# A change to a kernel

A Trainium2 kernel in raw Bass. Each change is traced through the code before it is run; then its result is given, and at the end why.

## The inputs

From the reference program:

~~~python
D_MODEL = 2048
BATCH = 1
SEQ = 256
DEPTH = 1
MEM_LEN = 256
EPS = 1e-6
GN_EPS = 1e-5
ROPE_THETA = 10000.0
HEAD_DIM = 64
ATT_Q_HEADS = 16
ATT_KV_HEADS = 2
ATT_WIDTH = ATT_Q_HEADS * HEAD_DIM
WINDOW = 128
BLOCK = 128
RET_HEADS = 4
RET_HEAD_DIM = 256
RET_WIDTH = RET_HEADS * RET_HEAD_DIM
RET_CHUNK = 128
MIX_WIDTH = ATT_WIDTH + RET_WIDTH
ATT_KV_WIDTH = ATT_KV_HEADS * HEAD_DIM
IN_COLS = ATT_WIDTH + 2 * ATT_KV_WIDTH + 4 * RET_WIDTH
XATT_HEADS = 4
XATT_HEAD_DIM = 128
XATT_WIDTH = XATT_HEADS * XATT_HEAD_DIM
PEER_HEADS = 8
PEER_N_KEYS = 128
PEER_N_EXPERTS = PEER_N_KEYS * PEER_N_KEYS
PEER_QUERY_DIM = 256
PEER_HALF_DIM = PEER_QUERY_DIM // 2
PEER_TOPK = 16
PEER_TOKEN_BLOCK = 128
kernel_name = "hymba_swa_retnet_peer_hybrid"
_drawn_inputs = setup_inputs
def setup_inputs(seed: int = 0) -> dict:
    key = jax.random.key(seed)
    ks = jax.random.split(key, 24)
    nrm = jax.random.normal
    f32 = jnp.float32
    def gain(k, n):
        return 1.0 + 0.02 * nrm(k, (DEPTH, n), f32)
    x = nrm(ks[0], (BATCH, SEQ, D_MODEL), f32)
    mem = nrm(ks[1], (BATCH, MEM_LEN, D_MODEL), f32)
    offsets = jax.random.randint(ks[2], (BATCH, 1), 0, 4096, dtype=jnp.int32)
    positions = offsets + jnp.arange(SEQ, dtype=jnp.int32)[None, :]
    return {
        "x": x,
        "mem": mem,
        "positions": positions,
        "mix_norm_gain": gain(ks[3], D_MODEL),
        "w_in": nrm(ks[4], (DEPTH, D_MODEL, IN_COLS), f32) * D_MODEL ** -0.5,
        "att_sinks": nrm(ks[5], (DEPTH, ATT_Q_HEADS), f32),
        "att_out_gain": gain(ks[6], ATT_WIDTH),
        "ret_out_gain": gain(ks[7], RET_WIDTH),
        "w_out": nrm(ks[8], (DEPTH, MIX_WIDTH, D_MODEL), f32) * MIX_WIDTH ** -0.5,
        "cross_norm_gain": gain(ks[9], D_MODEL),
        "mem_norm_gain": gain(ks[10], D_MODEL),
        "w_xq": nrm(ks[11], (DEPTH, D_MODEL, XATT_WIDTH), f32) * D_MODEL ** -0.5,
        "w_xk": nrm(ks[12], (DEPTH, D_MODEL, XATT_WIDTH), f32) * D_MODEL ** -0.5,
        "w_xv": nrm(ks[13], (DEPTH, D_MODEL, XATT_WIDTH), f32) * D_MODEL ** -0.5,
        "w_xo": nrm(ks[14], (DEPTH, XATT_WIDTH, D_MODEL), f32) * XATT_WIDTH ** -0.5,
        "ffn_norm_gain": gain(ks[15], D_MODEL),
        "w_peer_q": nrm(ks[16], (DEPTH, D_MODEL, PEER_HEADS * PEER_QUERY_DIM), f32) * D_MODEL ** -0.5,
        "peer_sub_keys": nrm(ks[17], (DEPTH, PEER_HEADS, 2, PEER_N_KEYS, PEER_HALF_DIM), f32) * PEER_HALF_DIM ** -0.5,
        "peer_u": nrm(ks[18], (DEPTH, PEER_N_EXPERTS, D_MODEL), f32) * D_MODEL ** -0.5,
        "peer_v": nrm(ks[19], (DEPTH, PEER_N_EXPERTS, D_MODEL), f32) * (PEER_HEADS * PEER_TOPK) ** -0.5,
        "final_norm_gain": 1.0 + 0.02 * nrm(ks[20], (D_MODEL,), f32),
    }
def setup_inputs(seed=0):
    import zlib
    import numpy as np
    out = dict(_drawn_inputs(seed))
    spreads = {}
    factors = {'att_sinks': 8.0,
     'att_out_gain': 4.74,
     'ret_out_gain': 8.0,
     'cross_norm_gain': 8.0,
     'mem_norm_gain': 8.0,
     'ffn_norm_gain': 52.975,
     'final_norm_gain': 8.286}
    for name, (base, spread) in spreads.items():
        noise = np.random.default_rng([zlib.crc32(name.encode()), seed]).standard_normal(out[name].shape)
        drawn = base * np.exp(spread * noise) if base else spread * noise
        out[name] = __import__('jax').numpy.asarray(drawn.astype(out[name].dtype))
    for name, factor in factors.items():
        out[name] = (out[name] * factor).astype(out[name].dtype)
    return out
~~~

## The kernel

This version passes the check below. Parts that the changes do not touch are left out, as marked.

~~~python
from contextlib import ExitStack
import concourse.bass as bass
# ... lines 3 to 8 stand in the diff
ACT = mybir.ActivationFunctionType
AX = mybir.AxisListType.X
P = 128
T = 256
TB = T // P
D = 2048
# ... lines 15 to 17 left out
HD, QH, KVH = 64, 16, 2
RH, RD = 4, 256
XH, XD = 4, 128
PH, NK, TOPK = 8, 128, 16
HP = 2 * PH
QA, KA, VA = 0, 1024, 1152
# ... lines 24 to 26 left out
RAW = 4
SPL = 3
BODY = 12
# ... lines 30 to 34 left out
FRONT = W_PQ + 32
U0 = FRONT
V0 = U0 + 2 * NK
# ... lines 38 to 45 stand in the diff
Y_AT = TB * IN_COLS
GN_AT = Y_AT + TB * D
QAT_AT = GN_AT + D
KT_AT = QAT_AT + 8 * T
P_AT = KT_AT + 2 * T
# ... lines 51 to 55 left out
MASK_AT = DEC_AT + 512
# ... lines 57 to 60 left out
IT_AT = KRT_AT + 2 * 512
# ... lines 62 to 76 stand in the diff
PI = 3.14159250
def hymba_layer(nc, x, mem, pos, gains, out_gains, w_front, w_u, w_v, sub_keys, sinks,
                ident_d, iota_d, mask_d, decay_d, zx_d, inv_d, x2_dram, out):
    ctx = ExitStack()
    with ctx:
        def sb(name, shape, dt=F32):
            return ctx.enter_context(nc.sbuf_tensor(name, shape, dt))
        def sem(name):
            return ctx.enter_context(nc.semaphore(name))
        big = sb("big", [P, BIG])
# ... lines 87 to 103 stand in the diff
        def at(off, *dims):
            n = 1
            for d in dims:
                n *= d
            v = big[:, off:off + n]
            if len(dims) == 2:
                v = v.rearrange("p (a b) -> p a b", a=dims[0])
            if len(dims) == 3:
                v = v.rearrange("p (a b c) -> p a b c", a=dims[0], b=dims[1])
# ... lines 113 to 118 stand in the diff
        KT = at(KT_AT, KVH, T)
        PR = at(P_AT, 1024)
# ... lines 121 to 125 left out
        MASK = at(MASK_AT, 2, P)
# ... lines 127 to 142 left out
        PX = at(PX_AT, XH * TB, T)
        PXT = at(PXT_AT, XH, TB, T)
        QPT = at(QPT_AT, HP, T)
        SK = at(SK_AT, HP, NK)
        S = at(S_AT, TB * PH, 2 * NK)
        W = at(0, NK, T)
# ... lines 149 to 154 stand in the diff
                                                            sem("x2_out"), sem("x2_in"), sem("out_done"))
        squares, var_ready, root_ready, normed = sem("squares"), sem("var_ready"), sem("root_ready"), sem("normed")
        xT_ready, xh_ready, xl_ready = sem("xT_ready"), sem("xh_ready"), sem("xl_ready")
        angles, sincos = sem("angles"), sem("sincos")
        tile_out = sem("tile_out")
        roped_a, qk_T, qk_copied = sem("roped_a"), sem("qk_T"), sem("qk_copied")
        scores, scores_read, exp_in, exp_out = sem("scores"), sem("scores_read"), sem("exp_in"), sem("exp_out")
        p_T, p_copied, o_ready, o_out = sem("p_T"), sem("p_copied"), sem("o_ready"), sem("o_out")
        roped, r_T, r_copied, inner, inner_out = sem("roped"), sem("r_T"), sem("r_copied"), sem("inner"), sem("inner_out")
        kz_ready, state, state_out = sem("kz_ready"), sem("state"), sem("state_out")
        ret_o, ret_o_out, ret_cross = sem("ret_o"), sem("ret_o_out"), sem("ret_cross")
        gate_ready, y_ready = sem("gate_ready"), sem("y_ready")
        x_scores, x_max, x_exp, x_prob, x_pT, x_pT_out, x_oT = (sem("x_scores"), sem("x_max"), sem("x_exp"), sem("x_prob"),
                                                               sem("x_pT"), sem("x_pT_out"), sem("x_oT"))
        x3_ready = sem("x3_ready")
# ... lines 170 to 193 stand in the diff
            for j in range(RAW, BODY):
                load(0, j, w_front[j])
            with sp.Fori(1, FRONT // BODY) as i:
                for j in range(BODY):
                    load(i * BODY, j, w_front[i * BODY + j])
            with sp.Fori(0, 2 * NK // BODY) as i:
                for j in range(BODY):
                    load(i * BODY + U0, j, w_u[i * BODY + j])
# ... lines 202 to 219 stand in the diff
                             (SINK, sinks.partition_broadcast(P))):
                pool.dma_start(dst, src).then_inc(const_in, 16)
            def rest_of(n0, j):
# ... lines 223 to 255 stand in the diff
            def square_sum(src, col):
                nc.scalar.activation(SQ, src, ACT.Square, accum_out=stats[:, col:col + 1]).then_inc(squares, 1)
# ... lines 258 to 262 left out
            def high(j, n0=0):
                act.wait_ge(raw_in[j % RAW], (n0 + (j // RAW * RAW + RAW)) * (16 // RAW))
                if not (isinstance(n0, int) and n0 + j < SPL):
                    act.wait_ge(used, n0 + (j - SPL + 1))
                nc.scalar.activation(whi[:, j % SPL, :], raw[:, j % RAW, :], ACT.Copy).then_inc(hi_done, 1)
# ... lines 268 to 284 left out
            act.wait_ge(used, W_IN)
            transposed_high(1)
            def exps(b):
                act.wait_ge(exp_in, b + 1)
# ... lines 289 to 304 stand in the diff
            for tb in range(TB):
                nc.scalar.activation(H[:, tb, GR:GR + 1024], H[:, tb, GR:GR + 1024], ACT.Silu).then_inc(gate_ready, 1)
# ... lines 307 to 339 left out
            for b in range(8):
                act.wait_ge(xT_ready, 8 * 4 + b + 1)
                nc.scalar.activation(xh[:, 2 * b:2 * b + 2, :],
                                     ps[:, b, :].rearrange("p (a b) -> p a b", a=2), ACT.Copy).then_inc(xh_ready, 1)
            for j in range(W_PQ, U0):
                high(j)
# ... lines 346 to 352 stand in the diff
                    gelu(0, j // 2 - 2)
            def body(i):
# ... lines 355 to 394 stand in the diff
                                     accum_out=stats[:, tb:tb + 1]).then_inc(squares, 1)
            root(5, 2)
        @block.vector
        def _(dve):
            n = [0]
            def step(ins):
                n[0] += 1
                ins.then_inc(dve_step, 1)
                dve.wait_ge(dve_step, n[0])
# ... lines 404 to 415 left out
            def norm_rows(src, gain, col):
                for tb in range(TB):
                    nc.vector.scalar_tensor_tensor(Y[:, tb, :], src[:, tb, :], stats[:, 160 + col + tb:161 + col + tb],
                                                   gain, ALU.mult, ALU.mult).then_inc(normed, 1)
            def transposed_low(first_count):
                for b in range(8):
                    dve.wait_ge(xh_ready, first_count + b + 1)
                    nc.vector.tensor_tensor(xl[:, 2 * b:2 * b + 2, :],
                                            ps[:, b, :].rearrange("p (a b) -> p a b", a=2),
# ... lines 425 to 430 stand in the diff
                step(nc.vector.tensor_scalar(ANG[:, 2, tb * 160:(tb + 1) * 160], INV, POSF[:, tb:tb + 1], None, ALU.mult))
# ... lines 432 to 453 left out
            def in_tile(t):
                c0, w = IN_TILES[t]
# ... lines 456 to 474 left out
            def rope_a(_):
# ... lines 476 to 478 left out
                for tb in range(TB):
                    for g in range(KVH):
                        src = H[:, tb, KA + g * HD:KA + (g + 1) * HD].unsqueeze(1).broadcast_to([P, 2, HD])
# ... lines 482 to 489 left out
            def softmax_in(b):
# ... lines 491 to 493 left out
                src = ps[:, 4:6, :].rearrange("p a b -> p (a b)")[:, 0:m * w].rearrange("p (a b) -> p a b", a=m)
# ... lines 495 to 539 left out
            def kz_rows(r):
                if r >= 2:
                    dve.wait_ge(state, r - 1)
                nc.vector.tensor_scalar(KZ[:, r % 2, :], H[:, 0, KR + r * RD:KR + (r + 1) * RD], ZX[:, 0, r:r + 1],
                                        None, ALU.mult).then_inc(kz_ready, 1)
            def state_copy(r):
# ... lines 546 to 551 stand in the diff
            do = {"tile": in_tile, "rope_a": rope_a, "qk": qk_copies, "sin": softmax_in, "ssum": softmax_sum,
# ... lines 553 to 586 left out
            for t in range(4):
                dve.wait_ge(used, W_OUT + 8 * t + 8)
                b = 2 * (t % 2)
                ins = nc.vector.tensor_tensor(X1[:, :, 512 * t:512 * t + 512], ps[:, b:b + 2, :],
# ... lines 591 to 610 left out
            for t in range(4):
                dve.wait_ge(used, W_XO + 2 * t + 2)
                b = 2 * (t % 2)
                dst = X1[:, :, 512 * t:512 * t + 512]
# ... lines 615 to 620 left out
            for t in range(4):
                dve.wait_ge(used, W_PQ + 8 * t + 8)
                b = 4 * (t % 2)
                nc.vector.tensor_copy(QPT[:, 4 * t:4 * t + 4, :], ps[:, b:b + 4, 0:T]).then_inc(tile_out, 1)
            for tb in range(TB):
                dve.wait_ge(key_scores, tb + 1)
# ... lines 627 to 632 stand in the diff
                v = at(o, *dims)
# ... lines 634 to 642 left out
            cand, cand2, top = small(TOPK * TOPK), small(TOPK * TOPK), small(TOPK)
# ... lines 644 to 650 stand in the diff
                def tick(ins):
# ... lines 652 to 682 left out
                dve.sem_clear(topk)
            top1 = stats[:, 0:16]
            step(nc.vector.tensor_copy(top1.unsqueeze(2), GE[:, :, 0:1]))
            nc.vector.tensor_tensor(GE, GE, top1.unsqueeze(2).broadcast_to([P, 16, TOPK]), ALU.subtract).then_inc(top_ready, 1)
            dve.wait_ge(top_exp, 1)
            step(nc.vector.reduce_sum(top1, GE, AX))
# ... lines 689 to 731 stand in the diff
                nc.vector.tensor_tensor(x2_back[:, tb, :], ps[:, 4 * tb:4 * tb + 4, :].rearrange("p a b -> p (a b)"),
                                        x2_back[:, tb, :], ALU.add).then_inc(x3_ready, 1)
            variances(2, 10)
            inverse_root(5, 2, EPS)
# ... lines 736 to 742 stand in the diff
                pe.wait_ge(normed if k != 2 else y_ready, {0: 2, 1: 4, 2: 1, 3: 6, 4: 8}[k])
                for b in range(8):
                    for c in range(2):
# ... lines 746 to 752 stand in the diff
                nc.tensor.matmul(out_ap, sh, ml, start=False, stop=False)
                return nc.tensor.matmul(out_ap, sl, mh, start=False, stop=stop)
            def rows_piece(n, c0, width, last_chunk, banks):
                pe.wait_ge(lo_done, n + 1)
                s = n % SPL
                for tb in range(TB):
                    for c in range(PW // width):
                        m = c0 + c
                        t = slice(tb * P, (tb + 1) * P)
                        cols = slice(c * width, (c + 1) * width)
# ... lines 763 to 765 left out
            def cols_piece(n, c0, last_chunk, banks):
                pe.wait_ge(lo_done, n + 1)
                s = n % SPL
                for c in range(2):
                    for b in range(4):
                        m = c0 + c
                        cols = slice(c * 512 + b * P, c * 512 + (b + 1) * P)
# ... lines 773 to 785 left out
            def qk_transposes(g):
                if g == 0:
                    pe.wait_ge(roped_a, 4)
# ... lines 789 to 802 stand in the diff
# ... lines 803 to 812 left out
            def p_transposes(b):
# ... lines 814 to 816 left out
                if b:
# ... lines 818 to 824 stand in the diff
# ... lines 825 to 832 left out
            def r_transposes(r):
# ... lines 834 to 838 left out
                for k, c0 in ((0, QR), (1, KR)):
# ... lines 840 to 846 stand in the diff
                if r == 0:
                    pe.wait_ge(o_out, len(BATCH))
                else:
                    pe.wait_ge(ret_o_out, r)
# ... lines 851 to 908 left out
            for h in range(XH):
# ... lines 910 to 916 stand in the diff
                for mb in range(TB):
                    ins = nc.tensor.matmul(ps[:, 4 + h, 0:T], VX[:, mb, h * XD:(h + 1) * XD], PXT[:, h, mb, :],
# ... lines 919 to 936 left out
            for tb in range(TB):
                for hp in range(HP):
# ... lines 939 to 997 stand in the diff
                        t = slice(tb * P, (tb + 1) * P)
                        cols = slice(c * 512, (c + 1) * 512)
# ... lines 1000 to 1006 stand in the diff
                for j in range(BODY):
                    v_piece(i * BODY, i * CHUNKS_PER_BODY, j)
# ... lines 1009 to 1015 left out
def _half(t, h):
    return TILE_END[t] - 8 + 4 * h + 3
PE_POINTS = {_half(3, 0): [("qk", 0)], _half(3, 1): [("qk", 1), ("s", 0)]}
for _b in range(7):
    _steps = ([("o", _b - 1)] if _b else []) + ([("s", _b + 1)] if _b < 5 else []) + ([("pt", _b)] if _b < 6 else [])
    PE_POINTS[_half(4 + _b // 2, _b % 2)] = _steps
PE_POINTS[_half(7, 1)] = [("rt", 0)]
# ... lines 1023 to 1034 stand in the diff
        DVE_ORDER.append(("ssum", _b))
    if _b:
# ... lines 1037 to 1041 left out
    if _b in (1, 3):
# ... lines 1043 to 1048 left out
for _r in range(4):
    DVE_ORDER += ([("cross", _r - 1)] if _r else []) + [("dec", _r), ("st", _r)] + \
# ... lines 1051 to 1057 stand in the diff
    return w.reshape(k, per, P, width).transpose(0, 2, 1, 3).reshape(k, P, PW)
# ... lines 1059 to 1101 left out
~~~

## The check

Each version is built for the chip and then run in the instruction-level simulator with its race detector on. The run must end, and the outputs must be finite and agree with the reference within bounds. A version can fail by a data race, a semaphore race, a deadlock, NaN or inf, wrong values, a read of memory that it has not written, or a refusal by the build. The simulator fills memory that was never written with NaN and refuses most reads of bytes that still belong to an earlier tile.

## Change 1, to the kernel above

~~~diff
--- before.py
+++ after.py
@@ -3,6 +3,7 @@
 from concourse import mybir
 F32 = mybir.dt.float32
 F32R = mybir.dt.float32r
+BF16 = mybir.dt.bfloat16
 I32 = mybir.dt.int32
 U32 = mybir.dt.uint32
 ALU = mybir.AluOpType
@@ -38,8 +39,13 @@
 END = V0 + 2 * NK
 assert FRONT % BODY == 0
 IN_TILES = [(0, 512), (512, 512), (1024, 256)] + [(QR + 512 * n, 512) for n in range(8)]
-PART1 = 72
 CHUNKS_PER_BODY = BODY // 2
+C_TABLES, C_GATE = 54, 60
+C_ONES = C_GATE - 2
+TOK_PAIRS = T // 2
+ACT_BANKS = 3
+POOL_END = V0 + 8
+assert POOL_END == V0 + BODY - RAW and POOL_END % BODY == 0 and CHUNKS_PER_BODY % ACT_BANKS == 0
 BIG = NK * T
 H_AT = 0
 MEM_AT, X_AT = 0, 4096
@@ -62,15 +68,17 @@
 ST_AT = IT_AT + RH * 256
 KZ_AT = ST_AT + 2 * 512
 SMALL_AT = KZ_AT + 2 * 256
-assert SMALL_AT + 1024 <= BIG
+IDENT_AT = BIG - P
+IOTA_AT = IDENT_AT - P
+assert SMALL_AT + 64 <= IOTA_AT
 X1_AT, FG_AT, QXT_AT = 0, 4096, 8192
 XR_AT = QRT_AT
 PX_AT, PXT_AT = QAT_AT, KT_AT
-QPT_AT = 19456
+C_FREE = 76
+QPT_AT = C_FREE * T
 SK_AT = QPT_AT + HP * T
 S_AT = SK_AT + HP * P
 TK_AT = S_AT + TB * HP * P
-assert QPT_AT >= (PART1 + 2) * T and TK_AT + 3000 <= BIG
 C1 = 6.28125
 C2 = 0.00193500518798828125
 C3 = 3.0199159819567e-07
@@ -87,17 +95,18 @@
         raw = sb("raw", [P, RAW, PW])
         whi = sb("whi", [P, SPL, PW], F32R)
         wlo = sb("wlo", [P, SPL, PW], F32R)
-        ident = sb("ident", [P, P])
-        iota = sb("iota", [P, P])
-        table = sb("table", [P, 3, T])
-        stats = sb("stats", [P, 256])
+        iota = sb("iota", [P, P], BF16)
+        i1_table = sb("i1_table", [P, T])
+        table = sb("table", [P, 4, T], BF16)
+        hot2_row = sb("hot2_row", [P, 2, P], BF16)
+        hot1_rows = sb("hot1_rows", [P, 2, 2, 3, P], BF16)
+        stats = sb("stats", [P, 240])
         first = ExitStack()
         xh = first.enter_context(nc.sbuf_tensor("xh", [P, DC, T], F32R))
         xl = first.enter_context(nc.sbuf_tensor("xl", [P, DC, T], F32R))
         first.close()
         x2_back = sb("x2_back", [P, TB, D])
-        onehots = sb("onehots", [P, 2 * 2 * 4 * P])
-        pick = sb("pick", [P, 2, 4])
+        last_gain = sb("last_gain", [P, D])
         gate_hi = sb("gate_hi", [P, 2, T], F32R)
         gate_lo = sb("gate_lo", [P, 2, T], F32R)
         ps = ctx.enter_context(nc.psum_tensor("ps", [P, 8, 512], F32))
@@ -113,6 +122,8 @@
             if len(dims) == 4:
                 v = v.rearrange("p (a b c d) -> p a b c d", a=dims[0], b=dims[1], c=dims[2])
             return v
+        ident = at(IDENT_AT, P)
+        TK_IOTA = at(IOTA_AT, P)
         H = at(H_AT, TB, IN_COLS)
         Y = at(Y_AT, TB, D)
         QAT = at(QAT_AT, 8, T)
@@ -149,6 +160,7 @@
         raw_in = [sem(f"raw_in{i}") for i in range(RAW)]
         hi_done = sem("hi_done")
         lo_done = sem("lo_done")
+        lo_v_done = sem("lo_v_done")
         used = sem("used")
         mem_in, x_in, ident_in, gain_in = sem("mem_in"), sem("x_in"), sem("ident_in"), [sem(f"gain_in{i}") for i in range(6)]
         const_in, xr_in, keys_in, x2_out, x2_in, out_done = (sem("const_in"), sem("xr_in"), sem("keys_in"),
@@ -170,24 +182,19 @@
         key_scores, key_scores_out = sem("key_scores"), sem("key_scores_out")
         topk, top_ready, top_exp, gates_ready, table_T, table_out = (sem("topk"), sem("top_ready"), sem("top_exp"),
                                                                     sem("gates_ready"), sem("table_T"), sem("table_out"))
-        gelu_done = sem("gelu_done")
-        buffer_free = sem("buffer_free")
-        picked, hot1, hot2, gate_mat, gated = sem("picked"), sem("hot1"), sem("hot2"), sem("gate_mat"), sem("gated")
+        gelu_done, act_taken = sem("gelu_done"), sem("act_taken")
+        hot1, hot2, gate_mat, gated = sem("hot1"), sem("hot2"), sem("gate_mat"), sem("gated")
         ghi_done, glo_done = sem("ghi_done"), sem("glo_done")
         dve_step, act_step = sem("dve_step"), sem("act_step")
         y_out = sem("y_out")
         block = ctx.enter_context(nc.Block())
-        def hot_a(q):
-            return onehots[:, q * 1024:q * 1024 + 512].rearrange("p (a b) -> p a b", a=4)
-        def hot_b(q):
-            return onehots[:, q * 1024 + 512:q * 1024 + 1024].rearrange("p (a b) -> p a b", a=4)
         u_flat = w_u.rearrange("n p c -> (n p) c")
         f_flat = w_front.rearrange("n p c -> (n p) c")
         v_half = w_v.rearrange("(a b) (h c) -> b h a c", b=NK, h=2)
         @block.sync
         def _(sp):
-            def load(n0, j, source):
-                sp.wait_ge(lo_done, n0 + (j - RAW + 1))
+            def load(n0, j, source, split=lo_done):
+                sp.wait_ge(split, n0 + (j - RAW + 1))
                 sp.dma_start(raw[:, j % RAW, :], source).then_inc(raw_in[j % RAW], 16)
             for j in range(RAW):
                 sp.dma_start(raw[:, j, :], w_front[j]).then_inc(raw_in[j], 16)
@@ -202,18 +209,20 @@
             rest = 2 * NK // BODY * BODY
             for j in range(rest, 2 * NK):
                 load(U0, j, w_u[j])
-            with sp.Fori(0, 2 * NK // BODY) as i:
-                for j in range(BODY):
-                    load(i * BODY + V0, j, v_half[i * CHUNKS_PER_BODY + j // 2, j % 2])
+            for j in range(BODY):
+                load(V0, j, v_half[j // 2, j % 2])
+            with sp.Fori(1, 2 * NK // BODY) as i:
+                for j in range(BODY):
+                    load(i * BODY + (V0 - POOL_END), j, v_half[i * CHUNKS_PER_BODY + j // 2, j % 2], lo_v_done)
             for j in range(rest, 2 * NK):
-                load(V0, j, v_half[j // 2, j % 2])
+                load(V0 - POOL_END, j, v_half[j // 2, j % 2], lo_v_done)
             for tb in range(TB):
                 sp.wait_ge(y_out, tb + 1)
                 sp.dma_start(out[0, tb * P:(tb + 1) * P, :], x2_back[:, tb, :]).then_inc(out_done, 16)
             sp.wait_ge(out_done, 32)
         @block.gpsimd
         def _(pool):
-            for dst, src in ((iota[:, :], iota_d), (MASK, mask_d.rearrange("p (a b) -> p a b", a=2)),
+            for dst, src in ((TK_IOTA, iota_d), (MASK, mask_d.rearrange("p (a b) -> p a b", a=2)),
                              (DEC, decay_d.rearrange("p (a b) -> p a b", a=RH)),
                              (ZX, zx_d.rearrange("p (a b) -> p a b", a=2)),
                              (INV, inv_d.partition_broadcast(P)), (POSI, pos),
@@ -223,33 +232,14 @@
                 pool.wait_ge(hi_done, n0 + (j + 1))
                 nc.gpsimd.tensor_tensor(wlo[:, j % SPL, :], raw[:, j % RAW, :], whi[:, j % SPL, :],
                                         ALU.subtract).then_inc(lo_done, 1)
-            with pool.Fori(0, V0 // BODY) as i:
+            with pool.Fori(0, POOL_END // BODY) as i:
                 for j in range(BODY):
                     rest_of(i * BODY, j)
-            for j in range(V0 // BODY * BODY, V0):
-                rest_of(0, j)
-            def hot_i2(g, q, first_use):
-                nc.gpsimd.tensor_copy(pick[:, q, :], table[:, 1, bass.ds(g * 4, 4)]).then_inc(picked, 1)
-                if not first_use:
-                    pool.wait_ge(gate_mat, g - 1)
-                    pool.sem_inc(buffer_free, 1)
-                pool.wait_ge(picked, 1)
-                for m in range(4):
-                    ins = nc.gpsimd.tensor_scalar(hot_b(q)[:, m, :], iota[:, :], pick[:, q, m:m + 1], None, ALU.is_equal)
-                ins.then_inc(hot2, 1)
-                pool.sem_clear(picked)
-            pool.wait_ge(table_out, 1)
-            pool.wait_ge(used, V0)
-            for q in range(2):
-                hot_i2(q, q, True)
-            with pool.Fori(1, T // 8) as i:
-                for q in range(2):
-                    hot_i2(i * 2 + q, q, False)
         @block.scalar
         def _(act):
             steps = [0]
             act.dma_start(at(MEM_AT, TB, D), mem[0].rearrange("(b p) d -> p b d", p=P)).then_inc(mem_in, 16)
-            act.dma_start(ident[:, :], ident_d).then_inc(ident_in, 16)
+            act.dma_start(ident, ident_d).then_inc(ident_in, 16)
             act.dma_start(at(X_AT, TB, D), x[0].rearrange("(b p) d -> p b d", p=P)).then_inc(x_in, 16)
             act.dma_start(at(GN_AT, D), gains[0:1, :].partition_broadcast(P)).then_inc(gain_in[0], 16)
             act.dma_start(at(QRT_AT, D), gains[1:2, :].partition_broadcast(P)).then_inc(gain_in[1], 16)
@@ -289,16 +279,10 @@
                 n, k = BATCH[b][3] - BATCH[b][2], BATCH[b][4]
                 nc.scalar.activation(PR[:, 0:n * k], PR[:, 0:n * k], ACT.Exp)
                 nc.scalar.activation(stats[:, 128:128 + n], stats[:, 144:144 + n], ACT.Exp).then_inc(exp_out, 1)
-            def inner_rows(r):
-                act.wait_ge(ret_o, r + 1)
-                nc.scalar.activation(Y[:, :, 1024 + r * RD:1024 + (r + 1) * RD],
-                                     ps[:, 6, :].rearrange("p (a b) -> p a b", a=TB), ACT.Copy).then_inc(ret_o_out, 1)
             for j in range(W_IN, W_OUT):
                 high(j)
-                for what, k in ACT_POINTS.get(j, ()):
-                    (exps if what == "exp" else inner_rows)(k)
-            for k in ACT_LAST:
-                inner_rows(k)
+                for b in ACT_POINTS.get(j, ()):
+                    exps(b)
             act.wait_ge(roped, 6)
             act.dma_start(at(GN_AT, D), out_gains.partition_broadcast(P)).then_inc(gain_in[5], 16)
             act.wait_ge(tile_out, 2 + len(IN_TILES))
@@ -346,7 +330,10 @@
             act.wait_ge(x2_out, 16)
             act.wait_ge(xl_ready, 34)
             def gelu(k0, c):
-                nc.scalar.activation(W[:, k0 + c, :], ps[:, c % 2, 0:T], ACT.Gelu).then_inc(gelu_done, 1)
+                nc.scalar.activation(W[:, k0 + c, :], ps[:, c % ACT_BANKS, 0:T], ACT.Gelu).then_inc(act_taken, 1)
+            def gelu_in_place(c):
+                a = ps[:, c % ACT_BANKS, 0:T]
+                nc.scalar.activation(a, a, ACT.Gelu).then_inc(gelu_done, 1)
             for j in range(BODY):
                 high(j, U0)
                 if j % 2 == 0 and j >= 4:
@@ -355,40 +342,56 @@
                 for j in range(BODY):
                     high(j, i * BODY + U0)
                     if j % 2 == 0:
-                        gelu(i * CHUNKS_PER_BODY - 2, j // 2)
-            with act.Fori(1, PART1 // CHUNKS_PER_BODY) as i:
+                        gelu(i * CHUNKS_PER_BODY - ACT_BANKS, j // 2 - 2 + ACT_BANKS)
+            with act.Fori(1, C_TABLES // CHUNKS_PER_BODY) as i:
                 body(i)
             act.wait_ge(top_ready, 1)
             GE = at(TK_AT, TB * PH, TOPK)
             nc.scalar.activation(GE, GE, ACT.Exp).then_inc(top_exp, 1)
-            act.wait_ge(table_out, 1)
-            with act.Fori(PART1 // CHUNKS_PER_BODY, NK // CHUNKS_PER_BODY) as i:
+            with act.Fori(C_TABLES // CHUNKS_PER_BODY, C_GATE // CHUNKS_PER_BODY) as i:
                 body(i)
-            tail = NK // CHUNKS_PER_BODY * CHUNKS_PER_BODY
-            for j in range(2 * tail, 2 * NK):
+            with act.Fori(C_GATE // CHUNKS_PER_BODY, NK // CHUNKS_PER_BODY) as i:
+                for j in range(BODY):
+                    high(j, i * BODY + U0)
+                    if j % 2 == 0:
+                        gelu_in_place(j // 2 - 2 + ACT_BANKS)
+            for j in range(NK // CHUNKS_PER_BODY * BODY, 2 * NK):
                 high(j, U0)
                 if j % 2 == 0:
-                    gelu(0, j // 2 - 2)
-            for k in range(NK - 2, NK):
-                act.wait_ge(used, U0 + 2 * k + 2)
-                gelu(0, k)
+                    gelu_in_place(j // 2 - 2)
+            def high_v(n0, j):
+                act.wait_ge(raw_in[j % RAW], (n0 + (j // RAW * RAW + RAW + V0 // RAW * RAW)) * (16 // RAW))
+                act.wait_ge(used, n0 + (V0 + j - SPL + 1))
+                nc.scalar.activation(whi[:, (V0 + j) % SPL, :], raw[:, j % RAW, :], ACT.Copy).then_inc(hi_done, 1)
+            def gated_high(k0, k):
+                nc.scalar.activation(gate_hi[:, k % 2, :], W[:, k0 + k, :], ACT.Copy).then_inc(ghi_done, 1)
+            assert V0 % RAW == 0
+            high_v(0, 0)
+            gelu_in_place(NK - 2)
+            high_v(0, 1)
+            high_v(0, 2)
+            gelu_in_place(NK - 1)
             act.wait_ge(used, V0)
+            act.wait_ge(gated, TOK_PAIRS)
+            act.wait_ge(act_taken, NK)
+            gated_high(0, 0)
+            gated_high(0, 1)
             act.dma_start(x2_back[:, :, :], x2_dram.rearrange("(b p) d -> p b d", p=P)).then_inc(x2_in, 16)
-            def v_body(n0, k0, js):
-                for j in js:
-                    act.wait_ge(raw_in[j % RAW], (n0 + (j // RAW * RAW + RAW + V0 // RAW * RAW)) * (16 // RAW))
-                    act.wait_ge(used, n0 + (V0 + j - SPL + 1))
-                    nc.scalar.activation(whi[:, (V0 + j) % SPL, :], raw[:, j % RAW, :], ACT.Copy).then_inc(hi_done, 1)
+            act.dma_start(last_gain[:, :], gains[4:5, :].partition_broadcast(P)).then_inc(gain_in[4], 16)
+            for j in range(3, BODY):
+                high_v(0, j)
+                if j % 2 == 0:
+                    gated_high(0, j // 2)
+            with act.Fori(1, 2 * NK // BODY) as i:
+                for j in range(BODY):
+                    high_v(i * BODY, j)
                     if j % 2 == 0:
-                        nc.scalar.activation(gate_hi[:, j // 2 % 2, :], W[:, k0 + j // 2, :], ACT.Copy).then_inc(ghi_done, 1)
-            assert V0 % RAW == 0
-            act.wait_ge(gated, T // 4)
-            with act.Fori(0, 2 * NK // BODY) as i:
-                v_body(i * BODY, i * CHUNKS_PER_BODY, range(BODY))
-            v_body(0, 0, range(2 * NK // BODY * BODY, 2 * NK))
+                        gated_high(i * CHUNKS_PER_BODY, j // 2)
+            for j in range(2 * NK // BODY * BODY, 2 * NK):
+                high_v(0, j)
+                if j % 2 == 0:
+                    gated_high(0, j // 2)
             act.wait_ge(glo_done, NK)
-            act.wait_ge(gated, T // 4)
-            act.dma_start(onehots[:, 0:D], gains[4:5, :].partition_broadcast(P)).then_inc(gain_in[4], 16)
             for tb in range(TB):
                 act.wait_ge(x3_ready, tb + 1)
                 nc.scalar.activation(at(0, TB, D)[:, tb, :], x2_back[:, tb, :], ACT.Square,
@@ -425,6 +428,7 @@
                                             xh[:, 2 * b:2 * b + 2, :], ALU.subtract).then_inc(xl_ready, 1)
             variances(4, 4)
             dve.wait_ge(const_in, 7 * 16)
+            step(nc.vector.tensor_copy(iota[:, :], TK_IOTA))
             TF = at(MEM_AT + 8192 + 1920, 2, TB * 160)
             step(nc.vector.tensor_copy(POSF, POSI))
             for tb in range(TB):
@@ -546,6 +550,9 @@
                 dve.wait_ge(state, r + 1)
                 nc.vector.tensor_copy(ST[:, r % 2], ps[:, 7, :].rearrange("p (a b) -> p a b", a=2)).then_inc(state_out, 1)
             def cross_rows(r):
+                dve.wait_ge(ret_o, r + 1)
+                nc.vector.tensor_copy(Y[:, :, 1024 + r * RD:1024 + (r + 1) * RD],
+                                      ps[:, 6, :].rearrange("p (a b) -> p a b", a=TB)).then_inc(ret_o_out, 1)
                 dve.wait_ge(ret_o_out, r + 1)
                 y = Y[:, 1, 1024 + r * RD:1024 + (r + 1) * RD]
                 nc.vector.scalar_tensor_tensor(y, ps[:, 7, 0:RD], ZX[:, 1, r:r + 1], y, ALU.mult, ALU.add).then_inc(ret_cross, 1)
@@ -627,6 +634,7 @@
                 nc.vector.tensor_copy(S[:, tb * PH:(tb + 1) * PH, :],
                                       ps[:, 4 * tb:4 * tb + 4, :].rearrange("p a (b c) -> p (a b) c", b=2)).then_inc(key_scores_out, 1)
             dve.wait_ge(key_scores_out, 2)
+            nc.vector.memset(W[:, C_ONES:C_FREE, :], 1.0)
             o = TK_AT
             def small(*dims):
                 nonlocal o
@@ -644,7 +652,7 @@
             where = small(TOPK).bitcast(U32)
             ab, abf = small(2, TOPK).bitcast(U32), small(2, TOPK)
             oh = small(2, TOPK, TOPK)
-            assert o <= BIG
+            assert o <= IOTA_AT
             LOW = -3.0e38
             with dve.Fori(0, TB * PH) as r:
                 k = [0]
@@ -689,43 +697,70 @@
             step(nc.vector.reciprocal(top1, top1))
             nc.vector.tensor_tensor(GE, GE, top1.unsqueeze(2).broadcast_to([P, 16, TOPK]), ALU.mult).then_inc(gates_ready, 1)
             dve.wait_ge(table_T, 1)
-            nc.vector.tensor_copy(table[:, 0:2, :], ps[:, 4, :].rearrange("p (a b) -> p a b", a=2))
-            nc.vector.tensor_copy(table[:, 2, :], ps[:, 5, 0:T]).then_inc(table_out, 1)
-            dve.wait_ge(table_out, 1)
-            def hot_i1(g, q, first_use):
-                if not first_use:
-                    dve.wait_ge(gate_mat, g - 1)
-                for m in range(4):
-                    ins = nc.vector.tensor_scalar(hot_a(q)[:, m, :], iota[:, :], table[:, 0, bass.ds(g * 4 + m, 1)],
-                                                  table[:, 2, bass.ds(g * 4 + m, 1)], ALU.is_equal, ALU.mult)
+            nc.vector.tensor_copy(i1_table[:, :], ps[:, 4, 0:T])
+            nc.vector.tensor_copy(table[:, 0, :], ps[:, 4, T:2 * T])
+            rest = at(TK_AT, 2, T)
+            step(nc.vector.tensor_copy(table[:, 1, :], ps[:, 5, 0:T]))
+            step(nc.vector.tensor_tensor(rest[:, 0, :], ps[:, 5, 0:T], table[:, 1, :], ALU.subtract))
+            step(nc.vector.tensor_copy(table[:, 2, :], rest[:, 0, :]))
+            step(nc.vector.tensor_tensor(rest[:, 1, :], rest[:, 0, :], table[:, 2, :], ALU.subtract))
+            step(nc.vector.tensor_copy(table[:, 3, :], rest[:, 1, :]))
+            step(nc.vector.memset(W[:, C_FREE:NK, :], 1.0))
+            def hot_i1(g, q):
+                for m in range(2):
+                    t = bass.ds(g * 2 + m, 1)
+                    parts = table[:, 1:4, t].broadcast_to([P, 3, P])
+                    ins = nc.vector.scalar_tensor_tensor(hot1_rows[:, q, m], iota[:, :].unsqueeze(1).broadcast_to([P, 3, P]),
+                                                         i1_table[:, t], parts, ALU.is_equal, ALU.mult)
                 ins.then_inc(hot1, 1)
-            def apply_gates(g, q):
+            def hot_i2(g):
+                nc.vector.tensor_tensor(hot2_row[:, :, :], iota[:, :].unsqueeze(1).broadcast_to([P, 2, P]),
+                                        table[:, 0, bass.ds(g * 2, 2)].unsqueeze(2).broadcast_to([P, 2, P]),
+                                        ALU.is_equal).then_inc(hot2, 1)
+            def take_chunk(k0, c, pairs):
+                dve.wait_ge(gelu_done, k0 + (c + 1 - C_ONES))
+                dve.wait_ge(gated, pairs)
+                nc.vector.tensor_tensor(W[:, k0 + c, :], ps[:, c % ACT_BANKS, 0:T], W[:, k0 + c, :], ALU.mult).then_inc(act_taken, 1)
+            def gate_step(i, j, last=TOK_PAIRS):
+                g = i * BODY + j
                 dve.wait_ge(gate_mat, g + 1)
-                w = W[:, :, bass.ds(g * 4, 4)]
-                nc.vector.tensor_tensor(w, ps[:, 2 + q, :].rearrange("p (m k) -> p k m", m=4), w, ALU.mult).then_inc(gated, 1)
-            dve.wait_ge(used, V0)
-            hot_i1(0, 0, True)
-            hot_i1(1, 1, True)
-            dve.wait_ge(gelu_done, NK)
-            apply_gates(0, 0)
-            with dve.Fori(0, T // 8 - 1) as i:
-                hot_i1(i * 2 + 2, 0, False)
-                apply_gates(i * 2 + 1, 1)
-                hot_i1(i * 2 + 3, 1, False)
-                apply_gates(i * 2 + 2, 0)
-            apply_gates(T // 4 - 1, 1)
-            def v_body(n0, k0, js):
-                for j in js:
+                if last > j + 1:
+                    hot_i2(g + 1)
+                if j % 2 == 0:
+                    take_chunk(i * CHUNKS_PER_BODY + (C_GATE - CHUNKS_PER_BODY), j // 2 - 2 + CHUNKS_PER_BODY, g)
+                dve.wait_ge(act_taken, i * CHUNKS_PER_BODY + (C_ONES + 1 + j // 2))
+                w = W[:, :, bass.ds(g * 2, 2)]
+                nc.vector.tensor_tensor(w, ps[:, 4 + j % 2, 0:T].rearrange("p (m k) -> p k m", m=2), w, ALU.mult).then_inc(gated, 1)
+                if last > j + 2:
+                    hot_i1(g + 2, j % 2)
+            hot_i2(0)
+            hot_i1(0, 0)
+            hot_i1(1, 1)
+            full = TOK_PAIRS // BODY
+            with dve.Fori(0, full) as i:
+                for j in range(BODY):
+                    gate_step(i, j)
+            for j in range(TOK_PAIRS - full * BODY):
+                gate_step(full, j, TOK_PAIRS - full * BODY)
+            for k in range(C_ONES + TOK_PAIRS // 2, NK):
+                take_chunk(0, k, TOK_PAIRS)
+            def v_step(n0, k0, j, split=True):
+                if split:
                     dve.wait_ge(hi_done, n0 + (V0 + j + 1))
                     s = (V0 + j) % SPL
-                    nc.vector.tensor_tensor(wlo[:, s, :], raw[:, j % RAW, :], whi[:, s, :], ALU.subtract).then_inc(lo_done, 1)
-                    if j % 2 == 0:
-                        dve.wait_ge(ghi_done, k0 + (j // 2 + 1))
-                        nc.vector.tensor_tensor(gate_lo[:, j // 2 % 2, :], W[:, k0 + j // 2, :],
-                                                gate_hi[:, j // 2 % 2, :], ALU.subtract).then_inc(glo_done, 1)
-            with dve.Fori(0, 2 * NK // BODY) as i:
-                v_body(i * BODY, i * CHUNKS_PER_BODY, range(BODY))
-            v_body(0, 0, range(2 * NK // BODY * BODY, 2 * NK))
+                    nc.vector.tensor_tensor(wlo[:, s, :], raw[:, j % RAW, :], whi[:, s, :], ALU.subtract).then_inc(lo_v_done, 1)
+                if j % 2 == 0:
+                    dve.wait_ge(ghi_done, k0 + (j // 2 + 1))
+                    nc.vector.tensor_tensor(gate_lo[:, j // 2 % 2, :], W[:, k0 + j // 2, :],
+                                            gate_hi[:, j // 2 % 2, :], ALU.subtract).then_inc(glo_done, 1)
+            dve.wait_ge(used, V0)
+            for j in range(BODY):
+                v_step(0, 0, j, split=V0 + j >= POOL_END)
+            with dve.Fori(1, 2 * NK // BODY) as i:
+                for j in range(BODY):
+                    v_step(i * BODY, i * CHUNKS_PER_BODY, j)
+            for j in range(2 * NK // BODY * BODY, 2 * NK):
+                v_step(0, 0, j)
             dve.wait_ge(x2_in, 16)
             dve.wait_ge(used, END)
             for tb in range(TB):
@@ -736,7 +771,7 @@
             dve.wait_ge(gain_in[4], 16)
             for tb in range(TB):
                 nc.vector.scalar_tensor_tensor(x2_back[:, tb, :], x2_back[:, tb, :], stats[:, 160 + tb:161 + tb],
-                                               onehots[:, 0:D], ALU.mult, ALU.mult).then_inc(y_out, 1)
+                                               last_gain[:, :], ALU.mult, ALU.mult).then_inc(y_out, 1)
         @block.tensor
         def _(pe):
             def transposes(k):
@@ -746,7 +781,7 @@
                         for tb in range(TB):
                             m = 2 * b + c
                             ins = nc.tensor.transpose(ps[:, b, (c * TB + tb) * P:(c * TB + tb + 1) * P],
-                                                      Y[:, tb, m * P:(m + 1) * P], ident[:, :])
+                                                      Y[:, tb, m * P:(m + 1) * P], ident)
                     ins.then_inc(xT_ready, 1)
             def three(out_ap, sh, sl, mh, ml, start, stop):
                 nc.tensor.matmul(out_ap, sh, mh, start=start, stop=False)
@@ -789,14 +824,14 @@
                     for k in range(KVH):
                         for tb in range(TB):
                             nc.tensor.transpose(ps[:, 6, (k * TB + tb) * P:(k * TB + tb + 1) * P],
-                                                at(P_AT + (tb * KVH + k) * P, P), ident[:, :])
+                                                at(P_AT + (tb * KVH + k) * P, P), ident)
                 else:
                     pe.wait_ge(qk_copied, 1)
                 for c in range(4):
                     for tb in range(TB):
                         m = c * TB + tb
                         ins = nc.tensor.transpose(ps[:, (4 if g == 0 else 6) + m // 4, (m % 4) * P:(m % 4 + 1) * P],
-                                                  H[:, tb, (4 * g + c) * P:(4 * g + c + 1) * P], ident[:, :])
+                                                  H[:, tb, (4 * g + c) * P:(4 * g + c + 1) * P], ident)
                 ins.then_inc(qk_T, 1)
             def head_scores(b):
                 g, tb, h0, h1, w = BATCH[b]
@@ -818,7 +853,7 @@
                     pe.wait_ge(o_out, b)
                 for m in range(8):
                     ins = nc.tensor.transpose(ps[:, 6 + m // 4, (m % 4) * P:(m % 4 + 1) * P], PR[:, m * P:(m + 1) * P],
-                                              ident[:, :])
+                                              ident)
                 ins.then_inc(p_T, 1)
             def head_outputs(b):
                 g, tb, h0, h1, w = BATCH[b]
@@ -840,7 +875,7 @@
                     for dc in range(2):
                         for tb in range(TB):
                             ins = nc.tensor.transpose(ps[:, 4 + k, (dc * TB + tb) * P:(dc * TB + tb + 1) * P],
-                                                      H[:, tb, c0 + r * RD + dc * P:c0 + r * RD + (dc + 1) * P], ident[:, :])
+                                                      H[:, tb, c0 + r * RD + dc * P:c0 + r * RD + (dc + 1) * P], ident)
                 ins.then_inc(r_T, 1)
             def r_inner(r):
                 pe.wait_ge(r_copied, r + 1)
@@ -910,7 +945,7 @@
                 for mb in range(TB):
                     for tb in range(TB):
                         ins = nc.tensor.transpose(ps[:, h, mb * T + tb * P:mb * T + (tb + 1) * P],
-                                                  PX[:, h * TB + tb, mb * P:(mb + 1) * P], ident[:, :])
+                                                  PX[:, h * TB + tb, mb * P:(mb + 1) * P], ident)
             ins.then_inc(x_pT, 1)
             pe.wait_ge(x_pT_out, 1)
             for h in range(XH):
@@ -939,59 +974,64 @@
                     ins = nc.tensor.matmul(ps[:, 4 * tb + hp // 4, hp % 4 * NK:(hp % 4 + 1) * NK],
                                            QPT[:, hp, tb * P:(tb + 1) * P], SK[:, hp, :], start=True, stop=True)
                 ins.then_inc(key_scores, 1)
-            def u_piece(n0, j):
-                pe.wait_ge(lo_done, n0 + (j + 1))
+            def u_piece(i, j):
+                if j % 2 == 0 and not (isinstance(i, int) and i == 0 and j < 2 * ACT_BANKS):
+                    pe.wait_ge(act_taken, i * CHUNKS_PER_BODY + (j // 2 - ACT_BANKS + 1))
+                pe.wait_ge(lo_done, i * BODY + (U0 + j + 1))
                 s = j % SPL
                 for c in range(8):
                     m = j % 2 * 8 + c
                     cols = slice(c * P, (c + 1) * P)
-                    ins = three(ps[:, j // 2 % 2, 0:T], whi[:, s, cols], wlo[:, s, cols], xh[:, m, :], xl[:, m, :],
+                    ins = three(ps[:, j // 2 % ACT_BANKS, 0:T], whi[:, s, cols], wlo[:, s, cols], xh[:, m, :], xl[:, m, :],
                                 m == 0, m == DC - 1)
                 ins.then_inc(used, 1)
-            def u_body(i):
-                for j in range(BODY):
-                    if j % 2 == 0:
-                        pe.wait_ge(gelu_done, i * CHUNKS_PER_BODY + (j // 2 - 1))
-                    u_piece(i * BODY + U0, j)
+            def gate_products(i, j):
+                pe.wait_ge(hot1, i * BODY + (j + 1))
+                pe.wait_ge(hot2, i * BODY + (j + 1))
+                if not (isinstance(i, int) and i == 0 and j < 2):
+                    pe.wait_ge(gated, i * BODY + (j - 1))
+                for m in range(2):
+                    for part in range(3):
+                        ins = nc.tensor.matmul(ps[:, 4 + j % 2, m * P:(m + 1) * P], hot1_rows[:, j % 2, m, part, :],
+                                               hot2_row[:, m, :], start=part == 0, stop=part == 2)
+                ins.then_inc(gate_mat, 1)
             pe.wait_ge(key_scores_out, 2)
             for j in range(BODY):
-                if j % 2 == 0 and j >= 4:
-                    pe.wait_ge(gelu_done, j // 2 - 1)
-                u_piece(U0, j)
-            with pe.Fori(1, PART1 // CHUNKS_PER_BODY) as i:
-                u_body(i)
+                u_piece(0, j)
+            with pe.Fori(1, C_TABLES // CHUNKS_PER_BODY) as i:
+                for j in range(BODY):
+                    u_piece(i, j)
             pe.wait_ge(gates_ready, 1)
             CH = at(TK_AT + 256, 2, T)
             GE = at(TK_AT, T)
             for k in range(3):
                 for tb in range(TB):
                     src = (CH[:, k, :] if k < 2 else GE)[:, tb * P:(tb + 1) * P]
-                    ins = nc.tensor.transpose(ps[:, 4 + k // 2, (k % 2 * TB + tb) * P:(k % 2 * TB + tb + 1) * P], src, ident[:, :])
+                    ins = nc.tensor.transpose(ps[:, 4 + k // 2, (k % 2 * TB + tb) * P:(k % 2 * TB + tb + 1) * P], src, ident)
             ins.then_inc(table_T, 1)
-            with pe.Fori(PART1 // CHUNKS_PER_BODY, NK // CHUNKS_PER_BODY) as i:
-                u_body(i)
-            for j in range(NK // CHUNKS_PER_BODY * BODY, 2 * NK):
-                if j % 2 == 0:
-                    pe.wait_ge(gelu_done, j // 2 - 1)
-                u_piece(U0, j)
-            def gate_products(g, q, first_use):
-                pe.wait_ge(hot1, g + 1)
-                pe.wait_ge(hot2, g + 1)
-                if not first_use:
-                    pe.wait_ge(gated, g - 1)
-                for m in range(4):
-                    ins = nc.tensor.matmul(ps[:, 2 + q, m * P:(m + 1) * P], hot_a(q)[:, m, :], hot_b(q)[:, m, :],
-                                           start=True, stop=True)
-                ins.then_inc(gate_mat, 1)
-            for q in range(2):
-                gate_products(q, q, True)
-            with pe.Fori(1, T // 8) as i:
-                for q in range(2):
-                    gate_products(i * 2 + q, q, False)
+            with pe.Fori(C_TABLES // CHUNKS_PER_BODY, C_GATE // CHUNKS_PER_BODY) as i:
+                for j in range(BODY):
+                    u_piece(i, j)
+            first = C_GATE // CHUNKS_PER_BODY
+            full = TOK_PAIRS // BODY
+            for j in range(BODY):
+                u_piece(first, j)
+                gate_products(0, j)
+            with pe.Fori(1, full) as i:
+                for j in range(BODY):
+                    u_piece(i + first, j)
+                    gate_products(i, j)
+            for j in range(2 * NK - (first + full) * BODY):
+                u_piece(first + full, j)
+                if full * BODY + j < TOK_PAIRS:
+                    gate_products(full, j)
             def v_piece(n0, k0, j, first=False, last=False):
                 if j % 2 == 0:
                     pe.wait_ge(glo_done, k0 + (j // 2 + 1))
-                pe.wait_ge(lo_done, n0 + (V0 + j + 1))
+                if isinstance(n0, int) and n0 + V0 + j < POOL_END:
+                    pe.wait_ge(lo_done, V0 + j + 1)
+                else:
+                    pe.wait_ge(lo_v_done, n0 + (V0 - POOL_END + j + 1))
                 s, g = (V0 + j) % SPL, j // 2 % 2
                 for tb in range(TB):
                     for c in range(2):
@@ -1000,7 +1040,8 @@
                         ins = three(ps[:, 4 * tb + 2 * (j % 2) + c, :], gate_hi[:, g, t], gate_lo[:, g, t], whi[:, s, cols],
                                     wlo[:, s, cols], first, last)
                 ins.then_inc(used, 1)
-            pe.wait_ge(gated, T // 4)
+            pe.wait_ge(gated, TOK_PAIRS)
+            pe.wait_ge(act_taken, NK)
             for j in range(BODY):
                 v_piece(0, 0, j, first=j < 2)
             with pe.Fori(1, 2 * NK // BODY) as i:
@@ -1023,12 +1064,7 @@
 for _r, _at in enumerate((_half(8, 1), _half(9, 0), _half(9, 1), _half(10, 0))):
     PE_POINTS[_at] = ([("ro", _r - 1)] if _r else []) + [("ri", _r), ("rs", _r)] + ([("rt", _r + 1)] if _r < 3 else [])
 PE_LAST = [("ro", 3)]
-ACT_POINTS = {}
-for _b in range(6):
-    ACT_POINTS.setdefault(_half(3 + (_b + 1) // 2, (_b + 1) % 2), []).append(("exp", _b))
-for _r, _at in enumerate((_half(9, 0), _half(9, 1), _half(10, 0))):
-    ACT_POINTS.setdefault(_at, []).append(("ret", _r))
-ACT_LAST = [3]
+ACT_POINTS = {_half(4 + _b // 2, _b % 2): [_b] for _b in range(6)}
 DVE_ORDER = [("tile", 0), ("tile", 1), ("tile", 2), ("rope_a", 0), ("qk", 0), ("tile", 3), ("qk", 1), ("sin", 0)]
 for _b in range(7):
     if _b < 6:
@@ -1051,7 +1087,7 @@
                  ([("rc", _r + 1), ("kz", _r + 1)] if _r < 3 else [])
     if _r == 2:
         DVE_ORDER.append(("tile", 9))
-DVE_ORDER += [("cross", 3), ("tile", 10), ]
+DVE_ORDER += [("cross", 3), ("tile", 10)]
 def _pieces(w, width):
     per = PW // width
     k = w.shape[0] // P // per
~~~

### Trace

1. Inventory of the diff.
 - Header: BF16; C_TABLES=54, C_GATE=60, C_ONES=58, ACT_BANKS=3, POOL_END=V0+8. `ident` and TK_IOTA move into `big` at 32640 and 32512. QPT_AT is now 76*256=19456.
 - Buffers: `iota` becomes bf16; new i1_table, table [4,T] bf16, hot2_row, hot1_rows, last_gain; stats shrinks to 240; onehots and pick go.
 - Semaphores: lo_v_done and act_taken added; picked and buffer_free removed.
 - SP: V loads after the first body wait on lo_v_done.
 - Pool: splits to POOL_END, one-hots removed.
 - ACT: direct gelu for chunks 0..57, in-place PSUM gelu after; inner_rows moves to DVE; exps move.
 - DVE: memsets of W, pair-wise gates, take_chunk, v_step.
 - PE: three u banks, gate products in banks 4 and 5 interleaved with u pieces, new v waits.

2. Space, in bytes per partition, with PW=1024. big 131072, raw 16384, whi and wlo 24576: 172032. iota 256, i1_table 1024, table 2048, hot2_row 512, hot1_rows 3072, stats 960: 7872. xh+xl 32768; the overlay x2_back 16384 + last_gain 8192 + gates 4096 = 28672 is smaller. Total 212672 against about 212,800. It fits by about 150 bytes. The printed stats columns stay below 240.

3. Asserts. U0%12=0 and 264=22*12, so POOL_END%12=0; V0%4=0; 6%3=0. SMALL_AT+1024<=32768 held before, so SMALL_AT+64<=32512 holds. `o <= IOTA_AT` leaves 32512-29696=2816 floats for small(). Visible pieces come to about 1900; lines 634-642 are left out and not guessed at.

4. Are ident and iota overwritten too early? W chunk 127 covers 32512..32767, exactly both. `memset(W[:, C_FREE:NK, :], 1.0)` follows `dve.wait_ge(table_T, 1)`, which is the last use of ident, and earlier steps of the same DVE block. TK_IOTA is copied to `iota` after const_in. The first memset covers floats 14848..19455, after key_scores_out; QPT starts at 19456, and ACT's direct gelus stop at chunk 57 = float 14847. The PX and PXT bytes there were consumed before the later W_PQ waits. `rest` overlays GE and CH only after table_T.

5. Gelu counts. Body i takes chunk 6i-2+j/2: i=1 gives 4..9, i=9 gives 52..57, so 58 direct ones match C_ONES. In place: i=10 starts at 58, i=20 ends at 123, the tail gives 124 and 125, then 126 and 127. The operand must be finished: chunk 6i-2+j/2 ends with piece 12i+j-3, and high waits `used` >= U0+12i+j-2, exact. Chunk 126 needs U0+254=V0-2, which high_v(0,0) waits for; 127 needs V0, from high_v(0,2).

6. act_taken is raised by ACT (58) and DVE (70). Can these mix? take_chunk(58) waits gelu_done>=1, raised by the in-place gelu behind all direct ones. The Trainium skill states ACT's queue is strict FIFO, and that increment fires on an operation issued after the last direct gelu on the same pipeline. The total is 128=NK.

7. PSUM banks in u. PE for chunk k waits act_taken >= k-2, so chunk k-3, the same bank k%3, has been read. First trip i=0, j<6 has no such wait but follows key_scores_out. Middle: chunk 61 waits 59, i.e. take_chunk(58). Last: chunk 127 waits 125. ACT writes in place, then DVE reads after gelu_done.

8. Interleaving, looking for a cycle. At g=0 PE does chunk 60's first piece (waits 58, direct only), then gate_products(0), which needs hot1>=1 and hot2>=1, both issued before the DVE loop. DVE step 0 gets gate_mat 1, issues hot_i2(1), takes 58 (gelu after piece 117), gates, issues hot_i1(2). PE at g=2 needs act_taken 59: met by step 0. In general PE at even g needs chunk 57+g/2, taken at step g-2, whose gate_mat is already out. ACT's gelu of 58+g/2 needs piece 117+g, while PE has done 120+g. Its high(2k+4) needs a raw load, which needs lo_done 2k+1, behind no DVE work. Last: g=127 is PE j=7 of the final 16; pieces 248..255 follow without gates, and DVE takes 122..127 after all gates. No cycle.

9. Gate buffers. hot2_row is single: hot_i2(g+1) waits gate_mat g+1. hot1_rows[q] is refilled for g+2 after the same wait. Bank 4+j%2 is rewritten for g only at gated >= g-1. The first products reach banks 4 and 5 after hot1, issued behind DVE's stepped reads of them. Three parts accumulate per m, with start only at part 0; m=1's start clears only bits of the finished m=0. The layout matches: output partition i1, columns i2, as W[:, k, t] needs.

10. Read after write on W. take_chunk waits gated>=g before its multiply; gate step g waits act_taken 59+6i+j//2 after it. Neighbouring gates touch disjoint columns. Chunks not yet taken hold 1.0 times earlier gates, so multiplying gelu in later is the same product.

11. Operands. Index values up to 127 are exact in bf16; the gate split into three bf16 parts retains fp32 accuracy. The scalar i1_table is fp32 [P,1]. Each DVE op has at most one PSUM input; PSUM writes are fp32. Both matmul operands are bf16.

12. V phase. SP's first body waits at most lo_done V0+8=POOL_END, Pool's last. Body 1, j=0 waits lo_v_done 12-8-3=1, raised by DVE for j=8, whose slot 0 matches. PE waits 12i-8+j+1, consistent; at tail j=252 the value 245 likewise. wlo reuse: DVE waits hi_done, behind ACT's `used` wait. gate_hi for chunk 2 follows high_v(0,4), `used`>=V0+2. x2_back, last_gain and gates over xh/xl follow `used`>=V0.

13. inner_rows moved: cross_rows waits ret_o, copies bank 6, raises ret_o_out and waits on it before its add. PE's next r_inner waits ret_o_out r; DVE performs cross(r-1) before dec(r), so no cycle. ACT no longer writes Y there; `tile_out` 13 needs tile 10, placed after cross 3. Some of DVE_ORDER is left out.

14. Weighing. No printed line gives a fault. The riskiest new access is take_chunk's read-modify-write of W among gate steps, closed by `dve.wait_ge(gated, pairs)` and the act_taken wait. Residual risk is the narrow space margin (about 150 bytes) and left-out lines. The forecast is a pass.

Verdict before the run: it passes the check (chance of passing: 80 in 100).

### Result

The version passed the check.

## Why change 1 passed

A near version failed with a semaphore race:

~~~text
SemaphoreRace: DVE (I-3042) increments semaphore 105:lo_done from 444 to 445 and is not ordered after SP (I-9557)'s wait for it >= 443, which can be met by Pool (I-505) (incremented it to 443) and also by this update: on hardware the wait may pass after either.
~~~

From that version to this one:

~~~diff
--- before.py
+++ after.py
@@ -46,5 +46,5 @@
 ACT_BANKS = 3
 POOL_END = V0 + 8
-assert POOL_END % BODY == 0 and CHUNKS_PER_BODY % ACT_BANKS == 0
+assert POOL_END == V0 + BODY - RAW and POOL_END % BODY == 0 and CHUNKS_PER_BODY % ACT_BANKS == 0
 BIG = NK * T
 H_AT = 0
@@ -161,4 +161,5 @@
         hi_done = sem("hi_done")
         lo_done = sem("lo_done")
+        lo_v_done = sem("lo_v_done")
         used = sem("used")
         mem_in, x_in, ident_in, gain_in = sem("mem_in"), sem("x_in"), sem("ident_in"), [sem(f"gain_in{i}") for i in range(6)]
@@ -193,6 +194,6 @@
         @block.sync
         def _(sp):
-            def load(n0, j, source):
-                sp.wait_ge(lo_done, n0 + (j - RAW + 1))
+            def load(n0, j, source, split=lo_done):
+                sp.wait_ge(split, n0 + (j - RAW + 1))
                 sp.dma_start(raw[:, j % RAW, :], source).then_inc(raw_in[j % RAW], 16)
             for j in range(RAW):
@@ -209,9 +210,11 @@
             for j in range(rest, 2 * NK):
                 load(U0, j, w_u[j])
-            with sp.Fori(0, 2 * NK // BODY) as i:
-                for j in range(BODY):
-                    load(i * BODY + V0, j, v_half[i * CHUNKS_PER_BODY + j // 2, j % 2])
+            for j in range(BODY):
+                load(V0, j, v_half[j // 2, j % 2])
+            with sp.Fori(1, 2 * NK // BODY) as i:
+                for j in range(BODY):
+                    load(i * BODY + (V0 - POOL_END), j, v_half[i * CHUNKS_PER_BODY + j // 2, j % 2], lo_v_done)
             for j in range(rest, 2 * NK):
-                load(V0, j, v_half[j // 2, j % 2])
+                load(V0 - POOL_END, j, v_half[j // 2, j % 2], lo_v_done)
             for tb in range(TB):
                 sp.wait_ge(y_out, tb + 1)
@@ -746,5 +749,5 @@
                     dve.wait_ge(hi_done, n0 + (V0 + j + 1))
                     s = (V0 + j) % SPL
-                    nc.vector.tensor_tensor(wlo[:, s, :], raw[:, j % RAW, :], whi[:, s, :], ALU.subtract).then_inc(lo_done, 1)
+                    nc.vector.tensor_tensor(wlo[:, s, :], raw[:, j % RAW, :], whi[:, s, :], ALU.subtract).then_inc(lo_v_done, 1)
                 if j % 2 == 0:
                     dve.wait_ge(ghi_done, k0 + (j // 2 + 1))
@@ -1026,5 +1029,8 @@
                 if j % 2 == 0:
                     pe.wait_ge(glo_done, k0 + (j // 2 + 1))
-                pe.wait_ge(lo_done, n0 + (V0 + j + 1))
+                if isinstance(n0, int) and n0 + V0 + j < POOL_END:
+                    pe.wait_ge(lo_done, V0 + j + 1)
+                else:
+                    pe.wait_ge(lo_v_done, n0 + (V0 - POOL_END + j + 1))
                 s, g = (V0 + j) % SPL, j // 2 % 2
                 for tb in range(TB):
~~~

The easiest place to break was the handover of the splitting from Pool to DVE at `POOL_END`. The message gives 444 as DVE's starting count, so V0 = 436. In the near version DVE also incremented `lo_done`.

SP's blamed wait for 443 is the load of V piece 10 (436+10-4+1). DVE's first split, piece 8, needs `hi_done` for piece 8. That rests on the load that waits for 441 and on `used` >= V0+6, which needs only 442 splits. Nothing there follows SP's wait for 443 or Pool's split of piece 6, so DVE's update could stand in for Pool's. SP could then reload raw slot 2 while Pool still reads piece 6 (not run).

The passing version ends DVE's split with `.then_inc(lo_v_done, 1)`. SP's first V body waits for at most V0+8 = 444 on `lo_done`, which only Pool raises. Later loads and PE pieces from `POOL_END` wait on `lo_v_done`, which only DVE raises. The assert `POOL_END == V0 + BODY - RAW` ties the switch to the first body's end. The rule, one wait met by increments of two unordered engines, comes from the message.

On a chip. No chip run of this version is shown, and a pass in the simulator leaves that open.

The trace in hindsight. The forecast was right. Step 12 decided it: "SP's first body waits at most lo_done V0+8=POOL_END, Pool's last", and body 1 starts at `lo_v_done` 1, both of which recount correctly. It checked that the counts are reached but did not ask whether another engine's increment could meet the same wait, the near version's fault. Step 6 asked that of `act_taken` only, and step 14 named `take_chunk` as riskiest instead. One clause of step 8 is too strong: the raw load's `lo_done` count is not "behind no DVE work", because that split follows ACT's `high(2k)`, whose `used` wait follows PE pieces that themselves wait for DVE's earlier takes and gates; all of these belong to earlier steps, so its finding of no cycle stands. Steps 3 and 13 rested partly on left-out lines (the remaining `small()` calls, `DVE_ORDER`). The result settles both, along with the narrow space margin and the interleaving of gate products with u pieces, for the checker only.

To carry over. When work counted by one semaphore passes from one engine to another, check for each wait near the handover whether the second engine's increment is ordered after that wait or after the first engine's increments that it counts; if it is ordered after neither and the wait can be met by either engine's increment, add that order or, as here, see that each engine has its own semaphore and every waiter switches at the matching count.
